# A change to a kernel

A Trainium2 kernel in raw Bass. Each change is traced through the code before it is run; then its result is given, and at the end why.

## The inputs

From the reference program:

~~~python
D_MODEL = 1024
BATCH = 1
SEQ = 256
DEPTH = 2
CHUNK = 64
N_MIXERS = 2
N_POOL_LAYERS = (DEPTH + 1) // 2
N_ATTN_LAYERS = DEPTH // 2
RMS_EPS = 1e-6
POOL_WINDOWS = (2, 4, 8, 16)
POOL_GROUPS = len(POOL_WINDOWS)
POOL_GW = D_MODEL // POOL_GROUPS
N_HEADS = 8
HEAD_DIM = 64
D_ATTN = N_HEADS * 2 * HEAD_DIM
Q_BLOCK = 128
ATTN_SCALE = HEAD_DIM ** -0.5
SUBLN_EPS = 1e-5
NEG_INF = -1e30
N_GROUPS = 4
EXPERTS_PER_GROUP = 8
N_EXPERTS = N_GROUPS * EXPERTS_PER_GROUP
TOP_K = 2
D_EXPERT = 512
DISPATCH_BLOCK = 256
kernel_name = "hybrid_pool_diffattn_hiermoe"
_drawn_inputs = setup_inputs
def setup_inputs(seed: int = 0) -> dict:
    key = jax.random.key(seed)
    ks = jax.random.split(key, 24)
    f32 = jnp.float32
    D = D_MODEL
    def nrm(k, shape, scale):
        return jax.random.normal(k, shape, f32) * scale
    return {
        "x": nrm(ks[0], (BATCH, SEQ, D), 1.0),
        "norm_mix_g": 1.0 + nrm(ks[1], (DEPTH, D), 0.02),
        "norm_ffn_g": 1.0 + nrm(ks[2], (DEPTH, D), 0.02),
        "pool_w": nrm(ks[3], (N_POOL_LAYERS, POOL_GROUPS, POOL_GW, POOL_GW), POOL_GW ** -0.5),
        "pool_scale": 1.0 + nrm(ks[4], (N_POOL_LAYERS, D), 0.02),
        "attn_wq": nrm(ks[5], (N_ATTN_LAYERS, D, D_ATTN), D ** -0.5),
        "attn_wk": nrm(ks[6], (N_ATTN_LAYERS, D, D_ATTN), D ** -0.5),
        "attn_wv": nrm(ks[7], (N_ATTN_LAYERS, D, D_ATTN), D ** -0.5),
        "attn_wo": nrm(ks[8], (N_ATTN_LAYERS, D_ATTN, D), D_ATTN ** -0.5),
        "attn_lq1": nrm(ks[9], (N_ATTN_LAYERS, HEAD_DIM), 0.1),
        "attn_lk1": nrm(ks[10], (N_ATTN_LAYERS, HEAD_DIM), 0.1),
        "attn_lq2": nrm(ks[11], (N_ATTN_LAYERS, HEAD_DIM), 0.1),
        "attn_lk2": nrm(ks[12], (N_ATTN_LAYERS, HEAD_DIM), 0.1),
        "attn_subln_g": 1.0 + nrm(ks[13], (N_ATTN_LAYERS, 2 * HEAD_DIM), 0.02),
        "moe_wg": nrm(ks[14], (DEPTH, D, N_GROUPS), D ** -0.5),
        "moe_bg": nrm(ks[15], (DEPTH, N_GROUPS), 0.01),
        "moe_we": nrm(ks[16], (DEPTH, D, N_EXPERTS), D ** -0.5),
        "moe_be": nrm(ks[17], (DEPTH, N_EXPERTS), 0.01),
        "moe_w1": nrm(ks[18], (DEPTH, N_EXPERTS, D, D_EXPERT), D ** -0.5),
        "moe_w3": nrm(ks[19], (DEPTH, N_EXPERTS, D, D_EXPERT), D ** -0.5),
        "moe_w2": nrm(ks[20], (DEPTH, N_EXPERTS, D_EXPERT, D), D_EXPERT ** -0.5),
        "final_g": 1.0 + nrm(ks[21], (D,), 0.02),
    }
def setup_inputs(seed=0):
    import zlib
    import numpy as np
    out = dict(_drawn_inputs(seed))
    spreads = {}
    factors = {'attn_lq1': 5.111,
     'attn_lk1': 8.0,
     'attn_subln_g': 10.373,
     'moe_bg': 9.282,
     'moe_be': 3.298,
     'final_g': 7.547,
     'attn_lq2': 8.0,
     'attn_lk2': 8.0}
    for name, (base, spread) in spreads.items():
        noise = np.random.default_rng([zlib.crc32(name.encode()), seed]).standard_normal(out[name].shape)
        drawn = base * np.exp(spread * noise) if base else spread * noise
        out[name] = __import__('jax').numpy.asarray(drawn.astype(out[name].dtype))
    for name, factor in factors.items():
        out[name] = (out[name] * factor).astype(out[name].dtype)
    return out
~~~

## The kernel

This version passes the check below. Parts that the changes do not touch are left out, as marked.

~~~python
import math
from contextlib import ExitStack
import numpy as np
import concourse.bass as bass
from concourse import mybir
F32 = mybir.dt.float32
I32 = mybir.dt.int32
ALU = mybir.AluOpType
ACT = mybir.ActivationFunctionType
AX = mybir.AxisListType.X
P = 128
S, D = 256, 1024
TH = S // P
KT = D // P
NH, HD = 8, 64
NG, EPG = 4, 8
NE = NG * EPG
F = 512
JT = F // P
SB = 32
NB = 2
CAP = SB * NB
PASSES = S // CAP
E4 = P // SB
GPB = 2
BODY = GPB * E4
ITERS = NE // BODY
KPR = KT // E4
NGRP = NE // E4
ACC = 4
# ... lines 31 to 37 left out
PEN = 1e30
LAM_INIT = 0.8 - 0.6 * math.exp(-0.3)
LW = P + S
NR = NG + NE
assert GPB % 2 == 0 and NGRP % 2 == 0
assert (CPE * NE) % RING == 0 and ACH % RING == 0 and (CPE * BODY) % RING == 0
C_ID, C_U, C_ONE, C_DIST = 0, P, 2 * P, 3 * P
C_IOTA = C_DIST + LW
C_PLACE = C_IOTA + CAP
C_GROUP = C_PLACE + NE
# ... lines 48 to 54 stand in the diff
    c[:, C_ID:C_ID + P] = np.eye(P)
    c[:, C_U:C_U + P] = i[:, None] < i[None, :]
    c[:, C_ONE:C_ONE + P] = 1.0
    for half, at, keys in ((0, 0, P), (1, P, S)):
        q, k = i[:, None] + half * P, np.arange(keys)[None, :]
# ... lines 60 to 63 left out
    for g, win in enumerate(WINDOWS):
        t = np.arange(S)
# ... lines 66 to 68 left out
        c[:, at:at + S] = band[:P]
        c[:, at + S:at + BW] = band[P:, P:]
    return c
def build(nc, x, norm_mix_g, norm_ffn_g, pool_w, pool_scale, wq, wk, wv, wo, lq1, lk1, lq2, lk2, subln_g,
          moe_wg, moe_bg, moe_we, moe_be, moe_w1, moe_w3, moe_w2, final_g, consts, out):
    with ExitStack() as ctx:
# ... lines 75 to 79 left out
        x_sb = sb("x_sb", [P, TH, D])
        h_sb = sb("h_sb", [P, TH, D])
        hT = sb("hT", [P, KT, S])
# ... lines 83 to 86 left out
        work = sb("work", [P, 6144])
        work2 = sb("work2", [P, 2304])
# ... lines 89 to 92 left out
        R = sb("R", [P, TH, NE + E4])
        W = sb("W", [P, TH, NE])
        A = sb("A", [P, TH, NE])
        small = sb("small", [P, 1088])
        cnt = sb("cnt", [P, NE + NGRP + 1], I32)
        ident, upper, ones = (cst[:, c:c + P] for c in (C_ID, C_U, C_ONE))
# ... lines 99 to 104 left out
        ssq, mean_x, root_x, newt_x = (small[:, c:c + 2] for c in (0, 2, 4, 6))
        junk_o = small[:, 800:1056].rearrange("p (t e) -> p t e", t=TH)
        rows = work2[:, 1280:1280 + D]
        ones_row = small[:, 832:832 + P]
        we_raw = work[:, 5632:6144].rearrange("p (l n) -> p l n", l=2)
        wg_raw = work2[:, 0:64].rearrange("p (l n) -> p l n", l=2)
        band = work[:, 0:len(WINDOWS) * BW]
        pw = work[:, 1536:1536 + 2048].rearrange("p (g c d) -> p g c d", g=4, c=2)
        mixT = work[:, 3584:3584 + 2048].rearrange("p (m s) -> p m s", m=KT)
        diag = work[:, 0:S].rearrange("p (t q) -> p t q", t=TH)
        qk = work[:, 0:4096].rearrange("p (m h s) -> p m h s", m=2, h=NH)
        qT = work[:, 0:2048].rearrange("p (h s) -> p h s", h=NH)
        kT = work[:, 2048:4096].rearrange("p (h s) -> p h s", h=NH)
        v_sb = work[:, 4096:6144].rearrange("p (t n) -> p t n", t=TH)
        prob = work2[:, 0:4 * LW].rearrange("p (b c w) -> p b c w", b=2, c=2)
        aT = work2[:, 4 * LW:6 * LW].rearrange("p (b w) -> p b w", b=2)
        xg = work[:, 0:4096].rearrange("p (u k b e s) -> p u k b e s", u=2, k=KT, b=NB, e=E4)
# ... lines 122 to 138 stand in the diff
        s_x = [sem("s_x0"), sem("s_x1")]
        s_c, s_band, s_pw, s_wraw, s_rb, s_lam = (sem(n) for n in ("s_c", "s_band", "s_pw", "s_wraw", "s_rb", "s_lam"))
        s_rows = sem("s_rows")
# ... lines 142 to 148 left out
        s_x2 = sem("s_x2")
# ... lines 150 to 162 left out
        s_vs = [sem("s_vs_v"), sem("s_vs_a")]
        s_q, s_qc = sem("s_q"), sem("s_qc")
        s_k = sem("s_k")
        s_S, s_L, s_ex, s_p = sem("s_S"), sem("s_L"), sem("s_ex"), sem("s_p")
        s_m = sem("s_m")
        s_aT, s_aTc, s_o = sem("s_aT"), sem("s_aTc"), sem("s_o")
        s_osq, s_oroot, s_os = sem("s_osq"), sem("s_oroot"), sem("s_os")
        s_oT, s_oTc, s_wo = sem("s_oT"), sem("s_oTc"), sem("s_wo")
        s_ls, s_le = sem("s_ls"), sem("s_le")
        STEPS = ("onehot", "gated", "xg", "xgc", "gu", "exp", "den", "sig", "gh", "act", "actT", "y", "yc_v", "yc_a",
                 "gt", "gtc", "sc", "shift", "passed", "wl0", "wl1", "wl2")
        def moe_sems(name):
            return {k: sem(f"{name}_{k}") for k in STEPS}
        s_xg1 = [sem("xg1_0"), sem("xg1_1")]
# ... lines 177 to 182 stand in the diff
            if j < 2:
                return (moe_w1, moe_w3)[j][layer, e, :, :].rearrange("(p k) n -> p (k n)", k=KT)
            return moe_w2[layer, e, :, :].rearrange("(p j) n -> p (j n)", j=JT)
# ... lines 186 to 192 left out
        def hT_gain(number):
            return gcol[:, (1, 0, 2)[number], :]
        block = ctx.enter_context(nc.Block())
        @block.sync
        def _(sp):
# ... lines 198 to 206 left out
            for t in range(TH):
                sp.dma_start(x_sb[:, t, :], x[0, t * P:(t + 1) * P, :]).then_inc(s_x[t], 16)
# ... lines 209 to 220 left out
            for layer in range(2):
# ... lines 222 to 226 left out
                def stream(it, c):
                    e, j = divmod(c - RING, CPE)
                    sp.wait_ge(used[j], it * BODY + (layer * NE + e + 1))
# ... lines 230 to 235 left out
                fb = more[layer]
                sp.wait_ge(s_route, layer + 1)
                most = sp.value_load(cnt[0:1, NE + NGRP:NE + NGRP + 1], min_val=0, max_val=S)
                with sp.If(most > CAP):
                    sp.wait_ge(main["y"], NE * (layer + 1))
                    with sp.Fori(0, PASSES - 1) as m:
                        with sp.If(most > CAP * m + CAP):
                            with sp.Fori(0, NE) as e:
# ... lines 244 to 246 left out
                                sp.wait_ge(fb["y"], n + 1)
                                sp.sem_inc(fb["passed"], 1)
# ... lines 249 to 258 left out
        def _(pool):
            def row(dst, src):
                return pool.dma_start(dst, src.to_broadcast([P] + list(src.shape[1:])))
# ... lines 262 to 268 left out
            pool.wait_ge(s_x2, 4)
            row(gain[:, :], final_g.rearrange("(a d) -> a d", a=1)).then_inc(gain_in, 16)
        @block.tensor
        def _(pe):
# ... lines 273 to 279 stand in the diff
            def keep_clock(products, bank):
                for _ in range(products):
                    pe.matmul(ps[:, bank, :], zero, cst[:, 0:512], start=True, stop=True)
            def broadcast(r, bank):
                p = slice(32 * r, 32 * r + 1)
                for i in range(2):
                    mm = pe.matmul(ps[:, bank + i, :], ones_row[p, :], rows[p, 512 * i:512 * (i + 1)], start=True, stop=True)
                mm.then_inc(s_bc, 1)
            def wait_hT(number, t):
                for s in s_hT:
                    pe.wait_ge(s, 2 * number + t + 1)
            def route(layer, number):
                if layer == 0:
                    pe.wait_ge(s_wr, 4)
                if layer == 0:
                    for t in range(TH):
                        transposes(number, t)
                for t in range(TH):
                    if t > 0 and layer == 1:
                        transposes(number, t)
                    wait_hT(number, t)
                    for k in range(KT):
                        mm = pe.matmul(ps[:, 5, t * 64:t * 64 + NR], hT[:, k, t * P:(t + 1) * P],
                                       wr[:, layer, k, :], start=(k == 0), stop=(k == KT - 1))
                mm.then_inc(s_lg, 1)
# ... lines 305 to 315 left out
            def gather(signal, u, r, bank=4, cols=slice(0, NB * P)):
                for q in range(KPR):
                    kt = KPR * r + q
                    for t in range(TH):
                        mm = pe.matmul(xg_ps(bank)[:, q, cols], h_sb[:, t, kt * P:(kt + 1) * P],
                                       onehot[:, u, t].rearrange("p b e s -> p (b e s)")[:, cols],
                                       start=(t == 0), stop=(t == TH - 1))
                mm.then_inc(signal, 1)
            def first_gather(s, placed):
                pe.wait_ge(s["onehot"], placed)
                for r in range(E4):
                    gather(s["xg"], 0, r, FIRST[r])
            def first_blocks(layer):
                pe.wait_ge(main["onehot"], layer * (NGRP + 1) + 1)
                for r in range(E4):
                    if r == E4 - 1:
                        pe.wait_ge(s_route, layer + 1)
                    gather(main["xg"], 0, r, FIRST[r], slice(0, P))
                most = pe.value_load(cnt[0:1, NE:NE + 1], min_val=0, max_val=S)
                with pe.If(most > SB):
                    pe.wait_ge(main["xgc"], (layer * (NGRP + 1) + 1) * E4)
# ... lines 337 to 343 stand in the diff
                    else:
                        with pe.If(count > SB):
                            step()
                def expert(k):
                    n1 = g * E4 + k + 1
                    count = tokens(k)
                    lo, hi = sorted((chunk(k, 0), chunk(k, 1)))
                    w = ring[:, lo:hi + 1:hi - lo, :].rearrange("p m (k n) -> p m k n", k=KT)
                    def gate_up(b, kts):
                        for kt in kts:
                            if k == 0 and b == 0 and kt % KPR == 0:
                                pe.wait_ge(s["xgc"], rounds + (kt // KPR + 1 - E4))
                            for j in range(JT):
                                mm = pe.matmul(gu_ps[SB * j:SB * (j + 1), b, :, :], xg[:, u, kt, b, k, :],
                                               w[:, :, kt, P * j:P * (j + 1)], start=(kt == 0 and b == 0),
                                               stop=(kt == KT - 1), skip_group_check=True)
                        return mm
                    gate_up(0, range(0, 4))
                    second_block(count, lambda: gate_up(1, range(0, 4)))
                    gate_up(0, range(4, 7))
                    second_block(count, lambda: gate_up(1, range(4, 8)))
                    gate_up(0, range(7, 8)).then_inc(s["gu"], 1)
                    if k == 0:
# ... lines 367 to 389 stand in the diff
                            for i in range(4):
                                mm = pe.matmul(y_ps[SB * i:SB * (i + 1), b, :], actT[:, b, SB * j:SB * (j + 1)],
                                               w[:, j, 256 * i:256 * (i + 1)], start=(j == 0 and b == 0),
                                               stop=(j == JT - 1), skip_group_check=True)
                        return mm
# ... lines 395 to 422 stand in the diff
                first_blocks(layer)
# ... lines 424 to 431 stand in the diff
                            c = CPE * (gg * E4 + k) + j
# ... lines 433 to 439 stand in the diff
                    with pe.If(most > CAP * m + CAP):
                        first_gather(fb, m * (NGRP + 1) + 1)
                        with pe.Fori(0, NGRP // 2) as pair:
                            for u in range(2):
                                g = m * NGRP + pair * 2 + u
                                def chunk(k, j, g=g):
# ... lines 446 to 452 stand in the diff
            broadcast(1, 6)
            pe.wait_ge(s_h, 2)
            pe.wait_ge(s_band, 16)
            for m in range(KT):
                at = (m // 2) * BW
                o = ps[:, m // 2, (m % 2) * S:(m % 2 + 1) * S]
                pe.matmul(o, h_sb[:, 0, m * P:(m + 1) * P], band[:, at:at + S], start=True, stop=False)
                mm = pe.matmul(o[:, P:S], h_sb[:, 1, m * P:(m + 1) * P], band[:, at + S:at + BW], start=False, stop=True)
                if m % 2 == 1:
                    mm.then_inc(s_mix, 1)
            pe.wait_ge(s_pw, 16)
            for t in range(TH):
                if t == 1:
                    pe.wait_ge(s_bcc, 1)
                for g in range(4):
                    if t == 0:
                        pe.wait_ge(s_mixT[g % 2], g // 2 + 1)
                    for c in range(2):
                        mm = pe.matmul(ps[:, 4 + 2 * t + g // 2, (g % 2) * S:(g % 2 + 1) * S],
                                       mixT[:, 2 * g + c, t * P:(t + 1) * P], pw[:, g, c, :],
                                       start=(c == 0), stop=(c == 1))
                mm.then_inc(s_po, 1)
# ... lines 475 to 477 left out
            def second_layer():
                transposes(1, 0)
                u = CPE * NE // RING + 1
                def matrix(c, kt):
                    return ring[:, c + kt // 4, :].rearrange("p (k n) -> p k n", k=4)[:, kt % 4, :]
                for t in range(TH):
                    wait_hT(1, t)
                    for kt in range(KT):
                        if t == 0 and kt % 4 == 0:
                            pe.wait_ge(loaded[kt // 4], 16 * u)
# ... lines 488 to 494 stand in the diff
                for t in range(TH):
# ... lines 496 to 504 stand in the diff
                            if h == 0 and kt % 4 == 0:
                                pe.wait_ge(loaded[2 + 2 * i + kt // 4], 16 * u)
                            mm = pe.matmul(ps[:, h % 2, i * S:(i + 1) * S], matrix(2 + 2 * i, kt)[:, h * P:(h + 1) * P],
                                           hT[:, kt, :], start=(kt == 0), stop=(kt == KT - 1))
                    mm.then_inc(s_q, 1)
                def scores(h):
                    pe.wait_ge(s_qc, h + 1)
                    if h == 0:
                        for s in s_vs:
# ... lines 514 to 516 left out
                    for queries, keys in ((slice(0, P), slice(0, P)), (slice(P, S), slice(0, S))):
                        for c in range(2):
                            r = slice(HD * c, HD * (c + 1))
                            cols = slice(queries.start, queries.start + keys.stop)
                            mm = pe.matmul(ps[:, 2 + c, cols], qT[r, h, queries], kT[r, h, keys], start=True, stop=True)
                    mm.then_inc(s_S, 1)
                def turn_weights(h):
# ... lines 524 to 529 left out
                    pe.transpose(bank[:, 2 * P:3 * P], qT[:, h, P:S], ident).then_inc(s_aT, 1)
# ... lines 531 to 539 left out
                def turn_output(h):
                    pe.wait_ge(s_os, h + 1)
                    for t in range(TH):
                        mm = pe.transpose(ps[:, 5 + h % 2, S + t * P:S + (t + 1) * P], h_sb[:, t, h * P:(h + 1) * P], ident)
                    mm.then_inc(s_oT, 1)
                def project(t, heads):
                    for h in heads:
# ... lines 547 to 549 left out
                        for i in range(2):
                            mm = pe.matmul(ps[:, 2 * t + i, :], qT[:, h, t * P:(t + 1) * P],
                                           matrix(6, h)[:, 512 * i:512 * (i + 1)], start=(h == 0), stop=(h == NH - 1))
                            if h == NH - 1:
                                mm.then_inc(s_wo, 1)
# ... lines 555 to 583 left out
                most = pe.value_load(cnt[0:1, NE + NGRP:NE + NGRP + 1], min_val=0, max_val=S)
                with pe.If(most > CAP):
                    passes(1, most)
            most = pe.value_load(cnt[0:1, NE + NGRP:NE + NGRP + 1], min_val=0, max_val=S)
# ... lines 588 to 593 left out
        def _(act_e):
            chain = [0]
            def norm(count, t, squares=None):
                squares = h_sb[:, t, :] if squares is None else squares
                if count == 0:
                    act_e.wait_ge(s_x[t], 16)
                else:
                    act_e.wait_ge(s_x2, 2 * (count - 1) + t + 1)
                one = slice(t, t + 1)
                act_e.activation(squares, x_sb[:, t, :], ACT.Square, accum_out=ssq[:, one]).then_inc(s_ssq, 1)
                act_e.wait_ge(s_ssq, 2 * count + t + 1)
                chain[0] += 1
                act_e.activation(root_x[:, one], ssq[:, one], ACT.Ln, scale=1.0 / D, bias=eps_x).then_inc(s_a, 1)
                act_e.wait_ge(s_a, chain[0])
                act_e.activation(root_x[:, one], root_x[:, one], ACT.Exp, scale=-0.5).then_inc(s_root, 1)
# ... lines 609 to 615 stand in the diff
                    kt = KPR * r + q
                    ins = act_e.mul(xg[:, u, kt].rearrange("p b e s -> p (b e s)")[:, cols], xg_ps(bank)[:, q, cols],
                                    gcol[:, 1 + layer, kt:kt + 1])
                return ins
            def gathered(s, layer, u, r, number, bank=4):
                act_e.wait_ge(s["xg"], number)
                with_gain(layer, u, r, bank, slice(0, NB * P)).then_inc(s["xgc"], 1)
            def first_gathered(s, layer, rounds):
                for r in range(E4):
                    gathered(s, layer, 0, r, rounds + r + 1, FIRST[r])
            def first_blocks_gathered(layer):
                for r in range(E4):
                    act_e.wait_ge(main["xg"], layer * (NGRP + 1) * E4 + r + 1)
                    with_gain(layer, 0, r, FIRST[r], slice(0, P)).then_inc(main["xgc"], 1)
                act_e.wait_ge(s_route, layer + 1)
                most = act_e.value_load(cnt[0:1, NE:NE + 1], min_val=0, max_val=S)
                with act_e.If(most > SB):
                    for r in range(E4):
                        act_e.wait_ge(s_xg1[layer], r + 1)
                        with_gain(layer, 0, r, FIRST[r], slice(P, 2 * P)).then_inc(s_xg1c[layer], 1)
            def group(s, layer, g, u, rounds, gates):
                for k in range(E4):
                    n1 = g * E4 + (k + 1)
# ... lines 639 to 652 stand in the diff
                    for gg in range(GPB):
                        group(main, layer, it * GPB + (layer * NGRP + gg), gg % 2,
                              it * (GPB * E4) + (layer * (NGRP + 1) + gg + 1) * E4,
                              lambda k, gg=gg: int(swapped(gg * E4 + k)))
                fb = more[layer]
                most = act_e.value_load(cnt[0:1, NE + NGRP:NE + NGRP + 1], min_val=0, max_val=S)
                with act_e.If(most > CAP):
                    with act_e.Fori(0, PASSES - 1) as m:
                        with act_e.If(most > CAP * m + CAP):
                            first_gathered(fb, layer, m * ((NGRP + 1) * E4))
                            with act_e.Fori(0, NGRP // 2) as pair:
                                for u in range(2):
                                    group(fb, layer, m * NGRP + pair * 2 + u, u, (m * (NGRP + 1) + pair * 2 + (u + 1)) * E4, lambda k: 0)
# ... lines 666 to 674 left out
            def copy_gain(number, dst, bank):
                act_e.wait_ge(s_bc, number)
                act_e.copy(dst, ps[:, bank:bank + 2, :].rearrange("p a b -> p (a b)")).then_inc(s_bcc, 1)
# ... lines 678 to 682 left out
            def normalise_tokens(layer, t):
                act_e.wait_ge(s_r, 4 * layer + t + 1)
                act_e.mul(h_sb[:, t, :].rearrange("p (k q) -> p k q", k=KT),
                          x_sb[:, t, :].rearrange("p (q k) -> p k q", k=KT), root_x[:, t:t + 1]).then_inc(s_hn, 1)
            act_e.wait_ge(gcol_in, 48)
            for t in range(TH):
                copy_hT(0, t)
                norm(1, t, work[:, 0:D])
# ... lines 691 to 696 left out
                norm(2, t)
            act_e.wait_ge(s_ls, 1)
            act_e.activation(small[:, 434:436], small[:, 432:434], ACT.Exp).then_inc(s_le, 1)
# ... lines 700 to 706 stand in the diff
            def output_root(h):
                act_e.wait_ge(s_o, h + 1)
                if h >= 1:
# ... lines 710 to 726 left out
            def copy_output(h):
                act_e.wait_ge(s_oT, h + 1)
                act_e.copy(qT[:, h, :], ps[:, 5 + h % 2, S:2 * S]).then_inc(s_oTc, 1)
# ... lines 730 to 747 left out
        def _(ve):
            chain = [0]
            def then(ins):
                chain[0] += 1
                ins.then_inc(s_v, 1)
                ve.wait_ge(s_v, chain[0])
            def newton(root, mean, factor):
                if root.shape[1] == 1:
                    then(ve.scalar_tensor_tensor(factor, root, mean, root, ALU.mult, ALU.mult))
                else:
                    then(ve.tensor_tensor(factor, root, root, ALU.mult))
                    then(ve.tensor_tensor(factor, factor, mean, ALU.mult))
                then(ve.scalar_tensor_tensor(root, factor, 1.5, root, ALU.add, ALU.mult))
            def root(count, t):
                one = slice(t, t + 1)
                ve.wait_ge(s_ssq, 2 * count + t + 1)
                then(ve.tensor_scalar(mean_x[:, one], ssq[:, one], -0.5 / D, -0.5 * RMS_EPS, ALU.mult, ALU.add))
                ve.wait_ge(s_root, 2 * count + t + 1)
                newton(root_x[:, one], mean_x[:, one], newt_x[:, one])
            def norm(count, t, g):
                root(count, t)
# ... lines 769 to 775 stand in the diff
                ve.sem_inc(s_r, 1)
            def sm(at, *shape):
                n = int(np.prod(shape))
                v = small[:, at:at + n]
                return v if len(shape) == 1 else v.rearrange("p (a b) -> p a b", a=shape[0])
            def wide(v, n):
                return v.unsqueeze(2).to_broadcast([P, v.shape[1], n])
            def numbers(n):
                return places[:, 0:n].unsqueeze(1).to_broadcast([P, TH, n])
            def first_max(vals, n, top, hit, index):
                then(ve.tensor_reduce(top, vals, AX, ALU.max))
                for t in range(TH):
                    ins = ve.scalar_tensor_tensor(hit[:, t, :], vals[:, t, :], top[:, t:t + 1], places[:, 0:n],
                                                  ALU.is_ge, ALU.mult)
                then(ins)
                then(ve.tensor_reduce(index, hit, AX, ALU.min))
            def route(layer):
                L = sm(192, TH, NR)
                hit = sm(264, TH, NE)
                M = sm(328, TH, NE)
# ... lines 796 to 803 left out
                for t in range(TH):
                    ins = ve.scalar_tensor_tensor(L[:, t, :], ps[:, 5, t * 64:t * 64 + NR], root_x[:, t:t + 1],
# ... lines 806 to 808 left out
                for t in range(TH):
                    ins = ve.tensor_scalar(M[:, t, :], group_of, gidx[:, t:t + 1], -PEN, ALU.not_equal, ALU.mult)
# ... lines 811 to 817 left out
                for t in range(TH):
                    ins = ve.scalar_tensor_tensor(A[:, t, :], places, idx2[:, t:t + 1], one1[:, t, :], ALU.is_equal, ALU.add)
                ins.then_inc(s_A, 1)
# ... lines 821 to 826 left out
                counts, most = sm(640, NE), sm(640 + NE, NGRP)
# ... lines 828 to 832 left out
            def gates(layer):
                eg, e2 = sm(400, TH, NG), sm(416, TH)
                gs, den, w1, w2 = sm(486, TH), sm(490, TH), sm(492, TH), sm(494, TH)
# ... lines 836 to 846 left out
            def place(s, gl, u):
                for t in range(TH):
                    ins = ve.tensor_tensor(onehot[:, u, t, :, :, :],
# ... lines 850 to 852 left out
                ins.then_inc(s["onehot"], 1)
            def gate_rows(s, n1, blocks, m):
                b = slice(0, blocks)
                ve.wait_ge(s["exp"], n1)
                ve.tensor_scalar(sg[:, 1, b, :], sg[:, 0, b, :], 1.0, None, ALU.add).then_inc(s["den"], 1)
                ve.wait_ge(s["den"], n1)
                ve.reciprocal(sg[:, 2, b, :], sg[:, 1, b, :]).then_inc(s["sig"], 1)
                ve.wait_ge(s["sig"], n1)
                ve.tensor_tensor(sg[:, 3, b, :], sg[:, 2, b, :], gu_ps[:, b, m, :], ALU.mult).then_inc(s["gh"], 1)
                ve.wait_ge(s["gh"], n1)
                ve.tensor_tensor(act[:, b, :], sg[:, 3, b, :], gu_ps[:, b, 1 - m, :], ALU.mult).then_inc(s["act"], 1)
                ve.wait_ge(s["act"], n1)
                for i in range(blocks):
                    ins = ve.transpose(actT[:, i, :].rearrange("p (q s) -> p q s", q=JT),
                                       act[:, i, :].rearrange("p (i q) -> p q i", q=JT))
                ins.then_inc(s["actT"], 1)
            def group(s, g, gl, u, placed, tokens, gates):
# ... lines 870 to 882 stand in the diff
                    else:
                        with ve.If(count > SB):
                            gate_rows(s, n1, NB, gates(k))
# ... lines 886 to 895 stand in the diff
                    for gg in range(GPB):
                        def tokens(k, gg=gg):
                            return ve.value_load(cnt[0:1, bass.ds(it * BODY + (gg * E4 + k), 1)], min_val=0, max_val=S)
                        group(main, it * GPB + (layer * NGRP + gg), it * GPB + gg, gg % 2,
                              it * GPB + (layer * (NGRP + 1) + gg + 1), tokens,
                              lambda k, gg=gg: int(swapped(gg * E4 + k)))
                fb = more[layer]
                most = ve.value_load(cnt[0:1, NE + NGRP:NE + NGRP + 1], min_val=0, max_val=S)
                with ve.If(most > CAP):
                    with ve.Fori(0, PASSES - 1) as m:
                        with ve.If(most > CAP * m + CAP):
                            ve.tensor_scalar(R[:, :, 0:NE], R[:, :, 0:NE], -float(CAP), None, ALU.add).then_inc(fb["shift"], 1)
                            ve.wait_ge(fb["shift"], m + 1)
                            place(fb, 0, 0)
                            with ve.Fori(0, NGRP // 2) as pair:
# ... lines 911 to 923 stand in the diff
            then(ve.memset(R[:, :, NE:NE + E4], 0.0))
            ve.memset(zero, 0.0).then_inc(s_z, 1)
            ve.wait_ge(s_bc, 1)
            for t in range(TH):
# ... lines 928 to 934 left out
            for t in range(TH):
                ve.wait_ge(s_po, t + 1)
                then(ve.tensor_tensor(h_sb[:, t, :], gain[:, :], ps[:, 4 + 2 * t:6 + 2 * t, :].rearrange("p a b -> p (a b)"),
                                      ALU.mult))
                ve.tensor_tensor(x_sb[:, t, :], x_sb[:, t, :], h_sb[:, t, :], ALU.add).then_inc(s_x2, 1)
# ... lines 940 to 942 left out
            for t in range(TH):
                token_factor(1, t)
            ve.wait_ge(s_c, 16)
# ... lines 946 to 952 stand in the diff
            ins.then_inc(s_diag, 1)
            ve.wait_ge(s_lam, 80)
            for i in range(2):
                then(ve.tensor_tensor(small[:, 700:764], lam4[:, 2 * i, :], lam4[:, 2 * i + 1, :], ALU.mult))
                then(ve.tensor_reduce(small[:, 432 + i:433 + i], small[:, 700:764], AX, ALU.add))
            ve.sem_inc(s_ls, 1)
            ve.wait_ge(s_le, 1)
            lam = small[:, 436:437]
            then(ve.tensor_tensor(lam, small[:, 434:435], small[:, 435:436], ALU.subtract))
            then(ve.tensor_scalar(lam, lam, LAM_INIT, None, ALU.add))
# ... lines 963 to 969 stand in the diff
            then(ve.tensor_copy(rrow[:, 1, :], ps[:, 4, 0:S]))
            def copy_queries_keys(h):
                ve.wait_ge(s_q, h + 1)
                ve.tensor_tensor(qk[:, :, h, :], ps[:, h % 2, :].rearrange("p (m s) -> p m s", m=2), rrow[:, :, :], ALU.mult)\
                  .then_inc(s_qc, 1)
            def logits(h):
                ve.wait_ge(s_S, h + 1)
                for c in range(2):
                    ve.scalar_tensor_tensor(prob[:, h % 2, c, :], dist, -(2.0 ** (-8.0 * (h + 1) / NH)),
                                            ps[:, 2 + c, 0:LW], ALU.mult, ALU.add).then_inc(s_L, 1)
                ve.wait_ge(s_L, 2 * (h + 1))
                for c in range(2):
                    for t, cols in ((0, slice(0, P)), (1, slice(P, LW))):
# ... lines 983 to 985 left out
            def weights(h):
# ... lines 987 to 991 left out
                for t, cols in ((0, slice(0, P)), (1, slice(P, LW))):
                    ins = ve.tensor_scalar(prob[:, h % 2, 1, cols], prob[:, h % 2, 1, cols], r[:, 2 + t:3 + t], None, ALU.mult)
# ... lines 994 to 999 left out
            def normalise(h):
                ve.wait_ge(s_osq, h + 1)
                then(ve.tensor_scalar(mean_o, small[:, 460:462], -0.5 / (2 * HD), -0.5 * SUB_EPS, ALU.mult, ALU.add))
                ve.wait_ge(s_oroot, h + 1)
                newton(small[:, 464:466], mean_o, newt_o)
                for t in range(TH):
                    ins = ve.scalar_tensor_tensor(h_sb[:, t, h * P:(h + 1) * P], ps[:, 5 + h % 2, t * P:(t + 1) * P],
                                                  small[:, 464 + t:465 + t], subg[:, :], ALU.mult, ALU.mult)
                ins.then_inc(s_os, 1)
            for h in range(NH + 3):
# ... lines 1010 to 1012 left out
                    logits(h - 1)
                if 3 <= h:
                    normalise(h - 3)
# ... lines 1016 to 1029 stand in the diff
        "attn_lq1", "attn_lk1", "attn_lq2", "attn_lk2", "attn_subln_g", "moe_wg", "moe_bg", "moe_we", "moe_be",
        "moe_w1", "moe_w3", "moe_w2", "final_g"]
def kernel(**inputs):
    import concourse.bacc as bacc
# ... lines 1034 to 1040 left out
    args.append(nc.dram_tensor("out_x", (1, S, D), F32, kind="ExternalOutput").ap())
# ... lines 1042 to 1044 left out
~~~

## The check

Each version is built for the chip and then run in the instruction-level simulator with its race detector on. The run must end, and the outputs must be finite and agree with the reference within bounds. A version can fail by a data race, a semaphore race, a deadlock, NaN or inf, wrong values, a read of memory that it has not written, or a refusal by the build. The simulator fills memory that was never written with NaN and refuses most reads of bytes that still belong to an earlier tile. The race detector takes semaphore waits and drains, with what follows from them, as order. Queue order serves between TensorE's matmuls and transposes, except in the row-tile case below; on another engine it does not order a compute instruction's write after an earlier compute instruction's read, whatever the distance. It also counts as data races, when nothing orders them, two engines on one PSUM bank and 32-partition quadrant, reads included; two matmuls from different row tiles of one tiling mode into one bank and quadrant; and two Pool instructions in which different Q7 cores both read or both write the same 16 partitions, the cores being counted from each operand's start partition. A wait on an engine's compute instruction covers its earlier compute instructions. Most reads of SBUF or PSUM bytes last written under another tensor's name are refused, padding included.

## Change 1, to the kernel above

~~~diff
--- before.py
+++ after.py
@@ -48,7 +48,6 @@
 C_BAND = C_GROUP + NE
 BW = S + P
 C_ALL = C_BAND + len(WINDOWS) * BW
-FILL_LAST = 1
 def shape_constants():
     c = np.zeros((P, C_ALL), np.float32)
     i = np.arange(P)
@@ -122,17 +121,17 @@
         sg = work[:, 4096:5120].rearrange("p (m b f) -> p m b f", m=4, b=NB)
         act = work[:, 5120:5376].rearrange("p (b f) -> p b f", b=NB)
         actT = work[:, 5376:5632].rearrange("p (b r) -> p b r", b=NB)
-        y = hT.rearrange("p k s -> p (k s)").rearrange("p (b n) -> p b n", b=NB)
+        y = work[:, 5632:6144].rearrange("p (b n) -> p b n", b=NB)
         onehot = work2[:, 0:1024].rearrange("p (u t b e s) -> p u t b e s", u=2, t=TH, b=NB, e=E4)
-        gated = work2[:, 1024:1536].rearrange("p (t b e s) -> p t b e s", t=TH, b=NB, e=E4)
+        gated = work2[:, 1024:1536].rearrange("p (t b i s) -> p t b i s", t=TH, b=NB, i=4)
         gateT = work2[:, 1536:2048].rearrange("p (b s) -> p b s", b=NB)
         ps = ctx.enter_context(nc.psum_tensor("ps", [P, 8, 512], F32))
-        acc = ps[:, 0:4, :].rearrange("p (t n) w -> p t n w", t=TH)
+        acc = ps[:, 0:4, :].rearrange("p i (t n) -> p i t n", t=TH)
         def xg_ps(bank):
             return ps[:, bank, :].rearrange("p (k c) -> p k c", k=KPR)
         FIRST = (5, 7, 4, 6)
         gu_ps = ps[:, 5, :].rearrange("p (b m f) -> p b m f", b=NB, m=2)
-        gt_ps = ps[:, 4, :].rearrange("p (b s) -> p b s", b=NB)
+        gt_ps = ps[:, 7, :].rearrange("p (b s) -> p b s", b=NB)
         y_ps = ps[:, 6, :].rearrange("p (b n) -> p b n", b=NB)
         loaded = [sem(f"loaded{i}") for i in range(RING)]
         s_w = sem("s_w")
@@ -177,6 +176,8 @@
         s_xg1c = [sem("xg1c_0"), sem("xg1c_1")]
         main = moe_sems("m")
         more = [moe_sems("p0"), moe_sems("p1")]
+        def turned(number, t):
+            return (4, 0)[t] if number == 1 else 2 * t
         def use_before(layer):
             return layer * (CPE * NE + ACH) // RING
         def chunk_parts(layer, e, j):
@@ -273,7 +274,7 @@
             def transposes(number, t):
                 pe.wait_ge(s_x2, 2 * number + t + 1)
                 for k in range(KT):
-                    mm = pe.transpose(ps[:, 2 * t + k // 4, (k % 4) * P:(k % 4 + 1) * P],
+                    mm = pe.transpose(ps[:, turned(number, t) + k // 4, (k % 4) * P:(k % 4 + 1) * P],
                                       x_sb[:, t, :].rearrange("p (q k) -> p k q", k=KT)[:, k, :], ident)
                     if k % 4 == 3:
                         mm.then_inc(s_tr, 1)
@@ -337,7 +338,7 @@
                     for r in range(E4):
                         gather(s_xg1[layer], 0, r, FIRST[r], slice(P, 2 * P))
                     pe.wait_ge(s_xg1c[layer], E4)
-            def group(s, g, u, placed, rounds, fullest, tokens, chunk):
+            def group(s, g, u, placed, rounds, tokens, chunk):
                 def second_block(count, step):
                     if count is None:
                         step()
@@ -367,23 +368,16 @@
                         pe.wait_ge(s["onehot"], placed + 1)
                     else:
                         pe.wait_ge(s["xgc"], rounds + k)
-                    if k == 2:
-                        pe.wait_ge(s["gtc"], g + 1)
                     gather(s["xg"], 1 - u, k)
-                    if k == E4 - 1:
-                        keep_clock(FILL_LAST, 7)
-                    if k == 1:
-                        pe.wait_ge(s["gated"], g + 1)
-                        pe.wait_ge(s["xgc"], rounds + k + 1)
-                        for b in range(NB):
-                            for t in range(TH):
-                                mm = pe.transpose(gt_ps[:, b, t * P:(t + 1) * P],
-                                                  gated[:, t, b, :, :].rearrange("p e s -> p (e s)"), ident)
-                        mm.then_inc(s["gt"], 1)
+                    pe.wait_ge(s["gated"], n1)
+                    for b in range(NB):
+                        for t in range(TH):
+                            mm = pe.transpose(gt_ps[:, b, t * P:(t + 1) * P],
+                                              gated[:, t, b, :, :].rearrange("p i s -> p (i s)"), ident)
+                    mm.then_inc(s["gt"], 1)
                     pe.wait_ge(s["actT"], n1)
                     if k > 0:
-                        for half in ("yc_v", "yc_a"):
-                            pe.wait_ge(s[half], n1 - 1)
+                        pe.wait_ge(s["yc_a"], n1 - 1)
                     w = ring[:, chunk(k, 2), :].rearrange("p (j n) -> p j n", j=JT)
                     def down(b, js):
                         for j in js:
@@ -395,28 +389,23 @@
                     down(0, range(0, 3))
                     second_block(count, lambda: down(1, range(0, 4)))
                     down(0, range(3, 4)).then_inc(s["y"], 1)
-                    if k == E4 - 1:
-                        keep_clock(FILL_LAST, 7)
-                def scatter(blocks):
+                    def scatter(b, t):
+                        for i in range(4):
+                            r = slice(SB * i, SB * (i + 1))
+                            mm = pe.matmul(acc[:, i, t, :], gateT[r, b, t * P:(t + 1) * P], y[r, b, :],
+                                           start=False, stop=False, skip_group_check=True)
+                        return mm
+                    def second_scatter():
+                        pe.wait_ge(s["yc_a"], n1)
+                        for t in range(TH):
+                            scatter(1, t)
+                    pe.wait_ge(s["gtc"], n1)
+                    pe.wait_ge(s["yc_v"], n1)
+                    second_block(count, second_scatter)
                     for t in range(TH):
-                        for i in range(2):
-                            for b in range(blocks):
-                                mm = pe.matmul(acc[:, t, i, :], gateT[:, b, t * P:(t + 1) * P],
-                                               y[:, b, 512 * i:512 * (i + 1)], start=False, stop=False,
-                                               skip_group_check=True)
-                            mm.then_inc(s["sc"], 1)
+                        scatter(0, t).then_inc(s["sc"], 1)
                 for k in range(E4):
                     expert(k)
-                most = fullest()
-                for half in ("yc_v", "yc_a"):
-                    pe.wait_ge(s[half], g * E4 + E4)
-                if most is None:
-                    scatter(NB)
-                else:
-                    with pe.If(most > SB):
-                        scatter(NB)
-                    with pe.Else():
-                        scatter(1)
             def experts(layer):
                 u0 = use_before(layer)
                 pe.wait_ge(s_hn, 2 * (layer + 1))
@@ -424,8 +413,6 @@
                 with pe.Fori(0, ITERS) as it:
                     for gg in range(GPB):
                         g = it * GPB + (layer * NGRP + gg)
-                        def fullest(gg=gg):
-                            return pe.value_load(cnt[0:1, bass.ds(it * GPB + (NE + gg), 1)], min_val=0, max_val=S)
                         def tokens(k, gg=gg):
                             return pe.value_load(cnt[0:1, bass.ds(it * BODY + (gg * E4 + k), 1)], min_val=0, max_val=S)
                         def chunk(k, j, gg=gg):
@@ -433,7 +420,7 @@
                             pe.wait_ge(loaded[c % RING], (it * (CPE * BODY // RING) + (u0 + c // RING + 1)) * 16)
                             return c % RING
                         group(main, g, gg % 2, it * GPB + (layer * (NGRP + 1) + gg + 1),
-                              it * (GPB * E4) + (layer * (NGRP + 1) + gg + 1) * E4, fullest, tokens, chunk)
+                              it * (GPB * E4) + (layer * (NGRP + 1) + gg + 1) * E4, tokens, chunk)
             def passes(layer, most):
                 fb = more[layer]
                 with pe.Fori(0, PASSES - 1) as m:
@@ -446,7 +433,7 @@
                                     pe.wait_ge(fb[f"wl{j}"], (g * E4 + (k + 1)) * 16)
                                     return j
                                 placed = m * (NGRP + 1) + pair * 2 + (u + 1)
-                                group(fb, g, u, placed, placed * E4, lambda: None, lambda k: None, chunk)
+                                group(fb, g, u, placed, placed * E4, lambda k: None, chunk)
             pe.wait_ge(s_z, 1)
             pe.wait_ge(s_rows, 32)
             broadcast(0, 4)
@@ -488,7 +475,7 @@
                         if t == 0 and kt == KT - 2:
                             transposes(1, 1)
                         for i in range(2):
-                            mm = pe.matmul(ps[:, 2 * t + i, :], hT[:, kt, t * P:(t + 1) * P],
+                            mm = pe.matmul(ps[:, (6, 2)[t] + i, :], hT[:, kt, t * P:(t + 1) * P],
                                            matrix(0, kt)[:, 512 * i:512 * (i + 1)], start=(kt == 0), stop=(kt == KT - 1))
                     mm.then_inc(s_vp, 1)
                 pe.wait_ge(s_diag, 1)
@@ -496,9 +483,7 @@
                     mm = pe.matmul(ps[:, 4, t * P:(t + 1) * P], ones, diag[:, t, :], start=True, stop=True)
                 mm.then_inc(s_rr, 1)
                 def queries_keys(h):
-                    if h < 2:
-                        pe.wait_ge(s_vs[1 - h], 1)
-                    else:
+                    if h >= 2:
                         pe.wait_ge(s_qc, h - 1)
                     for i in range(2):
                         for kt in range(KT):
@@ -609,7 +594,7 @@
             def copy_hT(number, t):
                 act_e.wait_ge(s_tr, 4 * number + 2 * t + 1)
                 for k in range(4):
-                    ins = act_e.mul(hT[:, k, t * P:(t + 1) * P], ps[:, 2 * t, k * P:(k + 1) * P], hT_gain(number)[:, k:k + 1])
+                    ins = act_e.mul(hT[:, k, t * P:(t + 1) * P], ps[:, turned(number, t), k * P:(k + 1) * P], hT_gain(number)[:, k:k + 1])
                 ins.then_inc(s_hT[1], 1)
             def with_gain(layer, u, r, bank, cols):
                 for q in range(KPR):
@@ -639,14 +624,10 @@
                     act_e.wait_ge(s["gu"], n1)
                     act_e.activation(sg[:, 0, :, :], gu_ps[:, :, gates(k), :], ACT.Exp, scale=-1.0).then_inc(s["exp"], 1)
                     gathered(s, layer, 1 - u, k, rounds + k + 1)
-                    if k == 1:
-                        act_e.wait_ge(s["gt"], g + 1)
-                        act_e.copy(gateT[:, :, :], gt_ps).then_inc(s["gtc"], 1)
+                    act_e.wait_ge(s["gt"], n1)
+                    act_e.copy(gateT[:, :, :], gt_ps).then_inc(s["gtc"], 1)
                     act_e.wait_ge(s["y"], n1)
-                    for i in (2, 3):
-                        ins = act_e.copy(y[SB * k:SB * (k + 1), :, 256 * i:256 * (i + 1)],
-                                         y_ps[SB * i:SB * (i + 1), :, :])
-                    ins.then_inc(s["yc_a"], 1)
+                    act_e.copy(y[:, 1, :], y_ps[:, 1, :]).then_inc(s["yc_a"], 1)
             def experts(layer):
                 first_blocks_gathered(layer)
                 with act_e.Fori(0, ITERS) as it:
@@ -700,7 +681,7 @@
             for t in range(TH):
                 act_e.wait_ge(s_vp, t + 1)
                 act_e.wait_ge(s_r, 2 + t + 1)
-                act_e.mul(v_sb[:, t, 0:512], ps[:, 2 * t, :], root_x[:, t:t + 1]).then_inc(s_vs[1], 1)
+                act_e.mul(v_sb[:, t, 0:512], ps[:, (6, 2)[t], :], root_x[:, t:t + 1]).then_inc(s_vs[1], 1)
             def copy_weights(h):
                 act_e.wait_ge(s_aT, h + 1)
                 act_e.copy(aT[:, h % 2, :], ps[:, 4 + 3 * (h % 2), 0:LW]).then_inc(s_aTc, 1)
@@ -769,7 +750,7 @@
                 ve.scalar_tensor_tensor(h_sb[:, t, :], x_sb[:, t, :], root_x[:, t:t + 1], g, ALU.mult, ALU.mult).then_inc(s_h, 1)
             def copy_hT(number, t):
                 ve.wait_ge(s_tr, 4 * number + 2 * t + 2)
-                ve.tensor_tensor(hT[:, 4:8, t * P:(t + 1) * P], ps[:, 2 * t + 1, :].rearrange("p (k s) -> p k s", k=4),
+                ve.tensor_tensor(hT[:, 4:8, t * P:(t + 1) * P], ps[:, turned(number, t) + 1, :].rearrange("p (k s) -> p k s", k=4),
                                  hT_gain(number)[:, 4:8].unsqueeze(2).to_broadcast([P, 4, P]), ALU.mult).then_inc(s_hT[0], 1)
             def token_factor(count, t):
                 root(count, t)
@@ -870,13 +851,14 @@
                 ve.wait_ge(s["xg"], placed * E4)
                 place(s, gl + 1, 1 - u)
                 ve.wait_ge(s["onehot"], placed)
-                for t in range(TH):
-                    ins = ve.tensor_tensor(gated[:, t, :, :, :], onehot[:, u, t, :, :, :],
-                                           W[:, t, bass.ds(gl * E4, E4)].unsqueeze(1).unsqueeze(3).to_broadcast([P, NB, E4, SB]),
-                                           ALU.mult)
-                ins.then_inc(s["gated"], 1)
                 for k in range(E4):
                     n1 = g * E4 + (k + 1)
+                    for t in range(TH):
+                        ins = ve.tensor_tensor(gated[:, t, :, :, :],
+                                               onehot[:, u, t, :, k, :].unsqueeze(2).to_broadcast([P, NB, 4, SB]),
+                                               W[:, t, bass.ds(gl * E4 + k, 1)].unsqueeze(1).unsqueeze(3)
+                                               .to_broadcast([P, NB, 4, SB]), ALU.mult)
+                    ins.then_inc(s["gated"], 1)
                     count = tokens(k)
                     if count is None:
                         gate_rows(s, n1, NB, gates(k))
@@ -886,10 +868,7 @@
                         with ve.Else():
                             gate_rows(s, n1, 1, gates(k))
                     ve.wait_ge(s["y"], n1)
-                    for i in (0, 1):
-                        ins = ve.tensor_copy(y[SB * k:SB * (k + 1), :, 256 * i:256 * (i + 1)],
-                                             y_ps[SB * i:SB * (i + 1), :, :])
-                    ins.then_inc(s["yc_v"], 1)
+                    ve.tensor_copy(y[:, 0, :], y_ps[:, 0, :]).then_inc(s["yc_v"], 1)
             def experts(layer):
                 gates(layer)
                 with ve.Fori(0, ITERS) as it:
@@ -911,13 +890,17 @@
                                 for u in range(2):
                                     g = pair * 2 + u
                                     group(fb, m * NGRP + g, g, u, m * (NGRP + 1) + g + 1, lambda k: None, lambda k: 0)
-                                    ve.wait_ge(fb["sc"], ACC * (m * NGRP + g + 1))
-            def residual(t, done, before):
+                                    ve.wait_ge(fb["sc"], TH * E4 * (m * NGRP + g + 1))
+            def residual(t):
                 for i in range(2):
-                    ve.wait_ge(done, before + 2 * t + i + 1)
+                    ve.wait_ge(s_wo, 2 * t + i + 1)
                     xs = x_sb[:, t, 512 * i:512 * (i + 1)]
                     ins = ve.tensor_tensor(xs, xs, ps[:, 2 * t + i, :], ALU.add)
                 ins.then_inc(s_x2, 1)
+            def expert_residual(layer, t):
+                ve.wait_ge(main["sc"], TH * NE * (layer + 1) - TH + t + 1)
+                xs = x_sb[:, t, :].rearrange("p (i n) -> p i n", i=4)
+                ve.tensor_tensor(xs, xs, acc[:, :, t, :], ALU.add).then_inc(s_x2, 1)
             ve.memset(ones_row, 1.0)
             ve.memset(eps_x, RMS_EPS)
             ve.memset(eps_o, SUB_EPS)
@@ -946,7 +929,7 @@
             route(0)
             experts(0)
             for t in range(TH):
-                residual(t, main["sc"], ACC * (NGRP - 1))
+                expert_residual(0, t)
                 copy_hT(1, t)
                 token_factor(2, t)
                 ins = ve.tensor_scalar(diag[:, t, :], ident, root_x[:, t:t + 1], None, ALU.mult)
@@ -963,7 +946,7 @@
             then(ve.tensor_scalar(subg[:, :], subg[:, :], 1.0 - LAM_INIT, None, ALU.mult))
             for t in range(TH):
                 ve.wait_ge(s_vp, t + 1)
-                ve.tensor_scalar(v_sb[:, t, 512:1024], ps[:, 2 * t + 1, :], root_x[:, t:t + 1], None, ALU.mult)\
+                ve.tensor_scalar(v_sb[:, t, 512:1024], ps[:, (6, 2)[t] + 1, :], root_x[:, t:t + 1], None, ALU.mult)\
                   .then_inc(s_vs[0], 1)
             ve.wait_ge(s_rr, 1)
             then(ve.tensor_scalar(rrow[:, 0, :], ps[:, 4, 0:S], HD ** -0.5, None, ALU.mult))
@@ -1016,14 +999,14 @@
                 if 1 <= h <= NH:
                     weights(h - 1)
             for t in range(TH):
-                residual(t, s_wo, 0)
+                residual(t)
                 copy_hT(2, t)
                 token_factor(3, t)
             route(1)
             experts(1)
             ve.wait_ge(gain_in, 16)
             for t in range(TH):
-                residual(t, main["sc"], ACC * (2 * NGRP - 1))
+                expert_residual(1, t)
             for t in range(TH):
                 norm(4, t, gain[:, :])
 _INS = ["x", "norm_mix_g", "norm_ffn_g", "pool_w", "pool_scale", "attn_wq", "attn_wk", "attn_wv", "attn_wo",
~~~

### Trace

1. The diff, hunk by hunk:
 - `FILL_LAST` goes.
 - `y` moves from `hT` to `work[:, 5632:6144]` as [P, 2, 256]. `gated` becomes (t b i s). `acc` becomes (i, t, n) over banks 0 to 3. `gt_ps` moves from bank 4 to bank 7.
 - `turned(number, t)` is new: banks 4 and 0 for number 1, otherwise 2t. PE `transposes` uses it.
 - PE `group` loses `fullest`. The gate transposes and the scatter become per expert. `sc` rises by 2 per expert. `yc_a` is waited for only in `second_scatter` and before the next expert's `down`.
 - The calls of `group` in `experts` and `passes` lose an argument.
 - The value product moves to banks 6,7 and 2,3. `queries_keys` loses its `s_vs` waits.
 - On ACT, `copy_hT` uses `turned`, `gateT` is copied per expert, `yc_a` copies `y_ps[:, 1, :]`, and the `v_sb` half reads bank 6 or 2.
 - On DVE, `copy_hT` uses `turned`, `gated` is made per expert, `yc_v` copies `y_ps[:, 0, :]`, `expert_residual` is new, and the `v_sb` half reads bank 7 or 3.

2. Does the arithmetic of the new layout hold? `gated` holds 4 copies of 32 slots, so the transpose leaves the slot gates in each quadrant i of `gt_ps`, [128, 2, 256], 512 columns in all. `y[32i:32i+32, b, :]` holds output columns 256i to 256i+255. `acc[:, i, t, :]` therefore receives those columns for token half t, and `x_sb` viewed as "(i n)" with i=4 matches. The values agree.

3. Do the row tiles collide in the scatter? Operands starting at partition 32i make row tile i, and its outputs go to bank i only. Different row tiles therefore use different banks. Tokens t=0 and t=1 share bank i but also share a row tile. This is clean among TensorE writes.

4. Is anything reused too early inside a group?
 - `gated` for k+1 is overwritten by DVE after `ve.wait_ge(s["y"], n1)`. PE issued the gate transposes before the `down` that increments `y`, so that wait covers them.
 - `gateT` is overwritten by ACT after `gt` reaches n1+1. The transposes of n1+1 follow the scatter of n1 on PE, whose matmuls complete in program order per the Trainium skill's TensorE page.
 - `gt_ps` in bank 7 is rewritten after PE passed `pe.wait_ge(s["gtc"], n1)`.
 - `y` is rewritten after `y` reaches n1+1, which follows the scatter of n1.
 - Bank 6 is rewritten by `down` after `yc_a` n1-1 is met, with `yc_v` n1-1 already met before the previous scatter.
 All of these have a closing wait.

5. Who reads bank 6 after `down`? For expert 0 of layer 0, n1 = 1. PE does `down(0, range(3, 4)).then_inc(s["y"], 1)`. DVE then runs `ve.wait_ge(s["y"], n1)` and `ve.tensor_copy(y[:, 0, :], y_ps[:, 0, :])`. ACT runs `act_e.wait_ge(s["y"], n1)` and `act_e.copy(y[:, 1, :], y_ps[:, 1, :])`. `y_ps` is `ps[:, 6, :]` as (b n), so b=0 is columns 0 to 255 and b=1 is columns 256 to 511 of the one bank 6. Both copies cover all 128 partitions, hence all four quadrants.

6. Is one copy ordered behind the other? The removed DVE lines read `y_ps[SB * i:SB * (i + 1), :, :]` for i in (0, 1) and the removed ACT lines for i in (2, 3). Those were disjoint quadrants, needing no order. After the change, DVE's previous wait on ACT is `exp` n1, which precedes this ACT copy. ACT's earlier waits are `gu`, `xg`, `gt` and `y`, and none of these depends on DVE's `yc_v` n1. Neither engine waits for `yc_a` or `yc_v`; only PE does. Both copies are unconditional, whatever `count` is. The Trainium skill's PSUM page states that any two engines on one bank and quadrant collide, read against read at disjoint columns included. The check counts this as a data race. It arises at the first expert and at each of the 64 experts of the main path.

7. Is the residual read ordered? `expert_residual(0, 0)` waits for 2*32 - 2 + 0 + 1 = 63. The last expert's `scatter(0, 0).then_inc` makes `sc` 63, and PE goes on with `scatter(0, 1)` into banks 0 to 3. DVE at 63 reads `acc[:, :, 0, :]`, also banks 0 to 3, all quadrants. Without the fallback nothing orders the two. With it, the `fb["sc"]` waits would cover them. In layer 1, t=0 waits for 127 of 128, the same gap. This is a second bank conflict, later than the first.

8. Are the moved banks in the second layer safe? `transposes(1, 0)` writes banks 4 and 5 after `s_x2` is 3. The last bank 4 read by ACT precedes its `gtc`, which PE awaited. The last bank 5 reads precede `actT` and `gtc`. `transposes(1, 1)` writes banks 0 and 1 after `s_x2` is 4, hence after both residual reads. The value product in bank 6 follows `wait_hT(1, 0)`, which covers ACT's last `yc_a` copy even where `second_scatter` was skipped. Bank 7 follows `gtc`.

9. Do the removed `s_vs` waits matter? Queries for h=0 and h=1 write banks 0 and 1, last read by `copy_hT(1, 1)`, which `wait_hT(1, 1)` covers. The value product no longer uses these banks. The value compared in `scores` for h=0 is in left-out lines.

10. Do `y`'s new bytes overlap live data? `we_raw` shares `work[:, 5632:6144]`, and PE passes `pe.wait_ge(s_wr, 4)` in `route(0)` long before the first `y`. `v_sb` reaches those bytes too. Its DVE write for t=1 waits for `s_vp` 2, after the scatters on PE. `diag` over `xg` is ordered through `gtc` and then `sc`. The waits still balance, so no deadlock appears: `sc` ends at 64 per layer, and the passes wait for 8 per group, matching 2 per expert times 4.

11. Weighing: the unordered DVE and ACT reads of bank 6 occur on every schedule and input, from the first expert onward. The residual's read of banks 0 to 3 beside `scatter(0, 1)` is of the same class and comes later. The values would otherwise agree. The forecast is a data race, reported as a PSUM bank conflict between the `yc_v` and `yc_a` copies.

Verdict before the run: it fails with a data race (chance of passing: 4 in 100).

### Result

The version failed with a data race.

~~~text
PsumBankConflict: PSUM bank conflict (core 0): Activation READ(ps) and the earlier DVE READ(ps) both use PSUM bank 6, partitions 0-31, and nothing orders them: the earlier instruction is DVE instruction #76 and engine Activation is only synchronized with DVE instructions through #75.
Prior Instruction I-10503 : DVE TensorCopy wait:S[m_y]>=R[DVE_tmp_10500] out=[dt.float32@work_set+5632:[[6144, 128], [1, 256]]] in=[dt.float32@ps_set+3072:[[4096, 128], [1, 256]]]  update:S[m_yc_v]++1
Current Instruction I-9442 : ACT TensorCopy wait:S[m_y]>=R[Activation_tmp_9428] out=[dt.float32@work_set+5888:[[6144, 128], [1, 256]]] in=[dt.float32@ps_set+3328:[[4096, 128], [1, 256]]]  update:S[m_yc_a]++1
~~~

## Trying a fix

Step 6 names this fault: ACT I-9442 (`m_yc_a`) is synchronized only through DVE #75, and I-10503 (`m_yc_v`), #76, reads bank 6 too. ACT must wait for `yc_v`. Step 7's residual needs the full `sc`; the fallback's bank-6 gather needs `yc_a` when `second_scatter` was skipped.

~~~diff
--- before.py
+++ after.py
@@ -424,4 +424,5 @@
             def passes(layer, most):
                 fb = more[layer]
+                pe.wait_ge(main["yc_a"], NE * (layer + 1))
                 with pe.Fori(0, PASSES - 1) as m:
                     with pe.If(most > CAP * m + CAP):
@@ -628,4 +629,5 @@
                     act_e.copy(gateT[:, :, :], gt_ps).then_inc(s["gtc"], 1)
                     act_e.wait_ge(s["y"], n1)
+                    act_e.wait_ge(s["yc_v"], n1)
                     act_e.copy(y[:, 1, :], y_ps[:, 1, :]).then_inc(s["yc_a"], 1)
             def experts(layer):
@@ -899,5 +901,5 @@
                 ins.then_inc(s_x2, 1)
             def expert_residual(layer, t):
-                ve.wait_ge(main["sc"], TH * NE * (layer + 1) - TH + t + 1)
+                ve.wait_ge(main["sc"], TH * NE * (layer + 1))
                 xs = x_sb[:, t, :].rearrange("p (i n) -> p i n", i=4)
                 ve.tensor_tensor(xs, xs, acc[:, :, t, :], ALU.add).then_inc(s_x2, 1)
~~~

ACT's read now follows DVE's `yc_v` copy, and the next DVE read follows ACT through `exp`, `actT` and `y`. DVE's copy waits on nothing ACT does after `y`, so no cycle arises. Counts 64 and 128 for `sc`, 32 and 64 for `yc_a`, are all reached. The remaining risk is a bank user or a semaphore count in the left-out lines; a pass is expected. Chance of passing: 84 in 100.

The patched version passed the check.

The run confirms that the three waits together pass; a chip was not tried. The patch cures the shared read of bank 6: Activation now starts after `yc_v`. It gives up the overlap of the two `y` copies, and the residual of t=0 no longer runs beside `scatter(0, 1)`. No run tested a hunk alone, and whether the run took the fallback that the wait in `passes` guards is not shown.

## Why change 1 failed

Two engines on one PSUM bank and 32-partition quadrant need an order, even for two reads of disjoint columns. The rule stands in the check's text and on the Trainium skill's PSUM page. Before the change the split by 32-partition slices kept the quadrants apart.

A chip can be harmed: that page measures such overlapping reads raising `PSUM_COLLISION` and mostly returning wrong data, and one semaphore releases both copies (not run).

The trace in hindsight. The forecast was right. Steps 5 and 6 decided it: the b split divides columns and not quadrants, and neither engine waits for the other.

Step 4 is too broad. Its wait for `yc_a` n1-1 stands under `if k > 0`; at a later group's first expert the order comes through `actT` n1, which follows `exp` n1 and so Activation's earlier copy. No step takes up the fallback's `first_gather` into bank 6, which the printed lines do not order after Activation's last copy when `second_scatter` was skipped; the wait added in `passes` gives that order.

The failing run stopped at bank 6, so step 7's second conflict was never reported. It is likely from the code, and the patched version closes it by waiting for the full 64 or 128.

Step 10's remark on `we_raw` rests partly on left-out lines, as its readers are not printed, and step 9 says that one value is left out.

To carry over. When PSUM work shared by two engines is re-split, check whether both now touch one bank and 32-partition quadrant with nothing that orders them, reads included, since disjoint columns do not separate them.
